# A change to a kernel

A Trainium2 kernel in raw Bass. Each change is traced through the code before it is run; then its result is given, and at the end why.

## The inputs

From the reference program:

~~~python
D_MODEL = 1024
BATCH = 1
SEQ = 2048
DEPTH = 1
DEC_BATCH = 8
DEC_SEQ = 4
PAST_LEN = 2048
PAGE_SIZE = 128
HEAD_DIM = 64
N_ATTN_HEADS = 8
ATTN_WIDTH = N_ATTN_HEADS * HEAD_DIM
CONV_WIDTH = D_MODEL - ATTN_WIDTH
CONV_KERNEL = 31
CONV_HIST = CONV_KERNEL - 1
IN_WIDTH = 3 * ATTN_WIDTH + 2 * CONV_WIDTH
DILATED_PATTERNS = ((128, 1), (512, 4), (2048, 16))
WINDOW_MAX = max(w for w, _ in DILATED_PATTERNS)
NUM_BUCKETS = 32
MAX_DISTANCE = WINDOW_MAX
D_FF = 4 * D_MODEL
N_MOD = 6
EPS = 1e-6
kernel_name = "hybrid_dilated_attn_conformer_conv_step"
_drawn_inputs = setup_inputs
def setup_inputs(seed: int = 0) -> dict:
    key = jax.random.key(seed)
    ks = jax.random.split(key, 24)
    f32 = jnp.float32
    winc = min(WINDOW_MAX, PAST_LEN)
    nrm = lambda k, shape, s: s * jax.random.normal(k, shape, f32)
    return {
        "x_prompt": nrm(ks[0], (BATCH, SEQ, D_MODEL), 1.0),
        "x_sample": nrm(ks[1], (DEC_BATCH, DEC_SEQ, D_MODEL), 1.0),
        "cache_k": nrm(ks[2], (DEPTH, DEC_BATCH, winc, N_ATTN_HEADS, HEAD_DIM), 1.0),
        "cache_v": nrm(ks[3], (DEPTH, DEC_BATCH, winc, N_ATTN_HEADS, HEAD_DIM), 1.0),
        "state_conv": nrm(ks[4], (DEPTH, DEC_BATCH, CONV_HIST, CONV_WIDTH), 0.5),
        "c_prompt": nrm(ks[5], (BATCH, D_MODEL), 1.0),
        "c_sample": nrm(ks[6], (DEC_BATCH, D_MODEL), 1.0),
        "rel_bias": nrm(ks[7], (NUM_BUCKETS, N_ATTN_HEADS), 0.5),
        "norm1_g": 1.0 + nrm(ks[8], (DEPTH, D_MODEL), 0.02),
        "norm2_g": 1.0 + nrm(ks[9], (DEPTH, D_MODEL), 0.02),
        "w_ada": nrm(ks[10], (DEPTH, D_MODEL, N_MOD * D_MODEL), 0.5 * D_MODEL ** -0.5),
        "b_ada": nrm(ks[11], (DEPTH, N_MOD * D_MODEL), 0.02),
        "w_in": nrm(ks[12], (DEPTH, D_MODEL, IN_WIDTH), D_MODEL ** -0.5),
        "q_norm_g": 1.0 + nrm(ks[13], (DEPTH, HEAD_DIM), 0.02),
        "k_norm_g": 1.0 + nrm(ks[14], (DEPTH, HEAD_DIM), 0.02),
        "conv_dw": nrm(ks[15], (DEPTH, CONV_KERNEL, CONV_WIDTH), CONV_KERNEL ** -0.5),
        "conv_dw_b": nrm(ks[16], (DEPTH, CONV_WIDTH), 0.02),
        "conv_ln_g": 1.0 + nrm(ks[17], (DEPTH, CONV_WIDTH), 0.02),
        "conv_ln_b": nrm(ks[18], (DEPTH, CONV_WIDTH), 0.02),
        "w_pw2": nrm(ks[19], (DEPTH, CONV_WIDTH, CONV_WIDTH), CONV_WIDTH ** -0.5),
        "w_o": nrm(ks[20], (DEPTH, D_MODEL, D_MODEL), D_MODEL ** -0.5),
        "w_ff1": nrm(ks[21], (DEPTH, D_MODEL, D_FF), D_MODEL ** -0.5),
        "w_ff2": nrm(ks[22], (DEPTH, D_FF, D_MODEL), D_FF ** -0.5),
    }
def setup_inputs(seed=0):
    import zlib
    import numpy as np
    out = dict(_drawn_inputs(seed))
    spreads = {}
    factors = {'rel_bias': 4.233,
     'norm1_g': 2.864,
     'norm2_g': 6.217,
     'q_norm_g': 30.769,
     'k_norm_g': 8.587,
     'conv_dw_b': 8.0,
     'conv_ln_g': 27.521,
     'conv_ln_b': 70.684}
    for name, (base, spread) in spreads.items():
        noise = np.random.default_rng([zlib.crc32(name.encode()), seed]).standard_normal(out[name].shape)
        drawn = base * np.exp(spread * noise) if base else spread * noise
        out[name] = jnp.asarray(drawn.astype(out[name].dtype))
    for name, factor in factors.items():
        out[name] = (out[name] * factor).astype(out[name].dtype)
    return out
~~~

## The kernel

This version passes the check below. Parts that the changes do not touch are left out, as marked.

~~~python
from contextlib import ExitStack
import numpy as np
import concourse.bass as bass
from concourse import mybir
F32 = mybir.dt.float32
F32R = mybir.dt.float32r
U32 = mybir.dt.uint32
I32 = mybir.dt.int32
ALU = mybir.AluOpType
ACT = mybir.ActivationFunctionType
AX = mybir.AxisListType
P = 128
# ... lines 13 to 15 left out
NT = SEQ // P
# ... lines 17 to 19 left out
H, DH = 8, 64
AW = H * DH
# ... lines 22 to 32 left out
EPS = 1e-6
# ... lines 34 to 40 left out
def rows_of(i):
    return P if i < NT else NS
# ... lines 43 to 79 left out
def build(nc, I, O):
# ... lines 81 to 98 left out
    with whole:
# ... lines 100 to 107 left out
        def keep(name, shape, dt=F32):
            return whole.enter_context(nc.sbuf_tensor(name, shape, dt))
# ... lines 110 to 148 left out
        def rsqrt(v, step, y, a, t):
            step(v.tensor_scalar(t.bitcast(U32), a.bitcast(U32), 1, None, ALU.logical_shift_right))
            step(v.tensor_scalar(y.bitcast(I32), t.bitcast(I32), -1.0, float(MAGIC), ALU.mult, ALU.add))
            for _ in range(3):
                step(v.scalar_tensor_tensor(out=t, in0=y, scalar=-0.5, in1=y, op0=ALU.mult, op1=ALU.mult))
                step(v.tensor_tensor(t, t, a, ALU.mult))
                step(v.scalar_tensor_tensor(out=y, in0=t, scalar=1.5, in1=y, op0=ALU.add, op1=ALU.mult))
# ... lines 156 to 165 left out
        with conv:
# ... lines 167 to 170 left out
            def cv(name, shape, dt=F32):
                return conv.enter_context(nc.sbuf_tensor(name, shape, dt))
# ... lines 173 to 191 left out
            def ff_load_up(sp, f, slot, half):
                src = I["w_ff1"][0, :, f * P:(f + 1) * P].rearrange("(k p) c -> p k c", p=P)
                sp.dma_start(ff_raw[:, slot, half * D:(half + 1) * D].rearrange("p (k c) -> p k c", k=KT), src).then_inc(ff_w_ld[slot], 16)
# ... lines 195 to 203 left out
            def load_qk_w(sp, k):
                sp.dma_start(w_ring4[:, k % 4], I["w_in"][0, k * P:(k + 1) * P, 0:2 * AW]).then_inc(qk_w_ld[k % 4], 16)
# ... lines 206 to 213 left out
            def fr(name, shape, dt=F32):
                return front.enter_context(nc.sbuf_tensor("vu_" + name, shape, dt))
# ... lines 216 to 225 left out
            ssq = fr("ssq", [P, NT + 1])
            rs_a = fr("rs_a", [P, 2])
            rs_t = fr("rs_t", [P, 2])
            z_ps = [front.enter_context(nc.psum_tensor(f"vu_z_ps{i}", [P, 512], F32)) for i in range(4)]
# ... lines 230 to 236 left out
            with ExitStack() as st:
                def sb(name, shape, dt=F32):
                    return st.enter_context(nc.sbuf_tensor(name, shape, dt))
                def ps(name, shape, dt=F32):
                    return st.enter_context(nc.psum_tensor(name, shape, dt))
# ... lines 242 to 286 left out
                rs_done, gain_done = sem("rs_done"), sem("gain_done")
# ... lines 288 to 292 left out
                with nc.Block() as block:
# ... lines 294 to 337 left out
                    def _(act):
# ... lines 339 to 365 left out
                        def square(i):
                            act.wait_ge(x_ld[i], 16)
                            if i == 0:
                                act.wait_ge(cT_pe, 1)
                                act.wait_ge(v0, 1)
                            else:
                                act.wait_ge(sq_done, 1)
                            act.activation(x_sq, x_in[:, i], ACT.Square, accum_out=ssq[:, i:i + 1]).then_inc(sq_done, 1)
                        def norm_x(i):
                            act.wait_ge(rs_done, 1)
# ... lines 376 to 413 left out
                    def _(pe):
# ... lines 415 to 419 left out
                        def partial(n):
# ... lines 421 to 423 left out
                            for half in range(2):
                                for j in range(4):
                                    k = 4 * half + j
                                    mm = pe.matmul(mod_ps[n % 2][32 * j:32 * j + 32, :], cT[:, k], w_ring[n % NW][:, k], start=half == 0, stop=half == 1)
# ... lines 428 to 442 left out
                        def table(g):
# ... lines 444 to 447 left out
                            if g < 3:
                                pe.matmul(tb_ps[g % 2][0:H, 0:RW], rel33[:], hotP[:, g * RW:(g + 1) * RW], start=True, stop=True).then_inc(tb_pe, 1)
# ... lines 450 to 484 left out
                    def _(v):
                        step = Chain(v, v0)
                        step(v.memset(ssq[:], 1.0))
                        step(v.memset(cT[:], 0.0))
                        v.wait_ge(sig_done, 1)
                        v.tensor_tensor(c_sb, c_sb, sig_c, ALU.mult).then_inc(silu_done, 1)
# ... lines 491 to 498 left out
                        for t in range(DS):
                            ins = v.tensor_scalar(pairE[:, :, :, t], relS[:].unsqueeze(1).to_broadcast([P, 4, H]), ownT[:, t:t + 1], None, ALU.mult)
                        step(ins)
                        v.sem_inc(rel_ready, 1)
# ... lines 503 to 505 left out
                        v.sem_inc(vec_done, 1)
                        def table(g):
                            v.wait_ge(tb_pe, g + 1)
                            if g < 3:
                                v.tensor_copy(biasB[:, g * RW:(g + 1) * RW], tb_ps[g % 2][0:H, 0:RW]).then_inc(tb_done, 1)
# ... lines 511 to 516 left out
                        def shifted(n):
# ... lines 518 to 520 left out
                            v.sem_inc(sel_d, 1)
# ... lines 522 to 535 left out
                        step(v.scalar_tensor_tensor(out=gain1[:], in0=modT[:, M_SC1:M_SC1 + 8, :], scalar=1.0,
                                                    in1=vecT[:, V_N1:V_N1 + 8].unsqueeze(2).to_broadcast([P, KT, 9]),
                                                    op0=ALU.add, op1=ALU.mult))
                        v.sem_inc(gain_done, 1)
                        v.wait_ge(sq_done, 2)
                        step(v.tensor_scalar(rs_a[:], ssq[:, 0:2], 1.0 / D, EPS, ALU.mult, ALU.add))
                        rsqrt(v, step, rstd1[:, 0:2], rs_a[:], rs_t[:])
                        v.sem_inc(rs_done, 1)
# ... lines 544 to 556 left out
            with ExitStack() as st:
                def sb(name, shape, dt=F32):
                    return st.enter_context(nc.sbuf_tensor("vu_" + name, shape, dt))
                def ps(name, shape, dt=F32):
                    return st.enter_context(nc.psum_tensor("vu_" + name, shape, dt))
# ... lines 562 to 566 left out
                v_sb = sb("v_sb", [P, 2, AW])
# ... lines 568 to 578 left out
                sq_done, rs_done = sm("sq_done"), sm("rs_done")
# ... lines 580 to 582 left out
                z_pe, hv = sm("z_pe"), sm("hv")
# ... lines 584 to 588 left out
                with nc.Block() as block:
                    @block.sync
                    def _(sp):
                        def load_x(i):
# ... lines 593 to 595 left out
                            sp.dma_start(x_in[0:rows_of(i), i % 2], src).then_inc(x_ld[i % 2], 16)
                        def load_q(d):
                            if d >= 4:
                                sp.wait_ge(q_pe, d - 3)
                            q, half = divmod(d, 2)
                            src = I["w_ada"][0, half * 4 * P:(half + 1) * 4 * P, 2 * D + q * QC:2 * D + (q + 1) * QC]
                            sp.dma_start(q_slot(d), src.rearrange("(k p) n -> p k n", p=P)).then_inc(q_ld[d % 4], 16)
                        def store_h(i):
# ... lines 604 to 606 left out
                            n = rows_of(i)
# ... lines 608 to 655 left out
                    def _(pool):
                        for i in (2, 5, 8):
                            pool.wait_ge(z_pe, NC * i)
                            copy_cache(pool, i // 3)
                        for h in range(H):
                            if h % 2 == 0:
                                pool.wait_ge(z_pe, NC * (9 + h // 2))
                            pool.dma_start(bias_d[h], brow_d[h:h + 1].to_broadcast([P, 3 * RW])).then_inc(rep_out, 16)
                        pool.wait_ge(rep_out, 16 * H)
                    @block.scalar
                    def _(act):
                        def square(i):
                            n = rows_of(i)
                            act.wait_ge(x_ld[i % 2], 16 * (i // 2))
                            act.activation(x_nrm[0:n], x_in[0:n, i % 2], ACT.Square, accum_out=ssq[0:n, i:i + 1]).then_inc(sq_done, 1)
                        def squares(i):
                            act.wait_ge(xt_pe, i)
                            act.wait_ge(x_nrmd, i)
                            square(i)
                            if i + 1 <= NT:
                                act.wait_ge(sq_done, i - 1)
                                square(i + 1)
                        def norm_x(i):
                            n = rows_of(i)
                            if i >= 2:
                                act.wait_ge(rs_done, i // 2)
# ... lines 682 to 693 left out
                        def split_hi(i):
                            n = rows_of(i)
                            act.wait_ge(h_done, i + 1)
                            if i >= 2:
                                act.wait_ge(z_pe, NC * (i - 1))
                                act.wait_ge(hs_out[i % 2], 32 * (i // 2))
                            act.activation(h_hi[:, i % 2, :, 0:n], h_full[:, :, 0:n], ACT.Copy).then_inc(hi_done, 1)
                        def outputs(i):
                            n = rows_of(i)
                            if i >= 2:
                                act.wait_ge(v_out[i % 2], 16 * (i // 2))
                            act.wait_ge(z_pe, 3 * i + 1)
                            act.activation(v_sb[0:n, i % 2], z_ps[(3 * i) % 4][0:n], ACT.Copy).then_inc(v_done, 1)
                            act.wait_ge(z_pe, 3 * i + 3)
                            if i >= 2:
                                act.wait_ge(glu_done, i - 1)
                            act.activation(gate[0:n, i % 2], z_ps[(3 * i + 2) % 4][0:n], ACT.Sigmoid).then_inc(gate_done, 1)
                        act.sem_inc(x_nrmd, 2)
                        act.sem_inc(h_done, 2)
                        act.sem_inc(hi_done, 2)
                        for i in range(2):
                            act.sem_inc(x_ld[i], 16)
# ... lines 716 to 733 left out
                    def _(v):
                        step = Chain(v, hv)
                        def split_lo(i):
                            n = rows_of(i)
# ... lines 738 to 740 left out
                        def modulate_sample():
                            v.wait_ge(xt_pe, NT + 1)
                            for k in range(KT):
                                view = h_full[:, k, 0:NS].rearrange("p (b t) -> p b t", t=DS)
                                step(v.tensor_tensor(view, xt_ps[:, k, 0:NS].rearrange("p (b t) -> p b t", t=DS),
                                                     gain1[:, k, 0:DB].unsqueeze(2).to_broadcast([P, DB, DS]), ALU.mult))
                                ins = v.tensor_tensor(view, view, modT[:, M_SH1 + k, 0:DB].unsqueeze(2).to_broadcast([P, DB, DS]), ALU.add)
                            ins.then_inc(h_done, 1)
                        def early(ops):
                            for s, j in ops:
# ... lines 751 to 756 left out
                                if j == TAPS - 1:
                                    step.need(step.last)
                                    v.sem_inc(dw_done, 1)
# ... lines 760 to 769 left out
                        def inverse(i):
                            m = min(2, NT + 1 - i)
                            v.wait_ge(sq_done, i + m - 2)
                            step(v.tensor_scalar(rstd1[:, i:i + m], ssq[:, i:i + m], 1.0 / D, EPS, ALU.mult, ALU.add))
                            step(v.tensor_copy(rs_a[:, 0:m], rstd1[:, i:i + m]))
                            rsqrt(v, step, rstd1[:, i:i + m], rs_a[:, 0:m], rs_t[:, 0:m])
                            v.sem_inc(rs_done, 1)
# ... lines 777 to 782 left out
                        v.sem_inc(lo_done, 2)
                        v.memset(gluT[:, :, 0:HIST], 0.0)
                        inverse(2)
                        for i in range(NT + 1):
                            n = rows_of(i)
# ... lines 788 to 793 left out
                            v.tensor_tensor(glu[0:n, i % 2], z_ps[(3 * i + 1) % 4][0:n], gate[0:n, i % 2], ALU.mult).then_inc(glu_done, 1)
# ... lines 795 to 818 left out
                        step(v.scalar_tensor_tensor(out=gain2[:], in0=modT[:, M_SC2:M_SC2 + 8, :], scalar=1.0,
                                                    in1=vecT[:, V_N2:V_N2 + 8].unsqueeze(2).to_broadcast([P, KT, 9]),
                                                    op0=ALU.add, op1=ALU.mult))
                    @block.tensor
                    def _(pe):
                        def turn_x(i):
                            n = rows_of(i)
# ... lines 826 to 831 left out
                        def products(i, columns):
                            n = rows_of(i)
                            pe.wait_ge(lo_done, i + 1)
                            for c in columns:
                                g = NC * i + c
                                if g >= 4:
                                    pe.wait_ge(glu_done, (g - 4) // 3 + 1)
                                z = z_ps[g % 4][0:n, :]
                                for k in range(KT):
                                    hi, lo = h_hi[:, i % 2, k, 0:n], h_lo[:, i % 2, k, 0:n]
                                    cols = slice(c * 512, (c + 1) * 512)
                                    pe.matmul(z, hi, w_hi[:, k, cols], start=k == 0, stop=False)
                                    pe.matmul(z, hi, w_lo[:, k, cols], start=False, stop=False)
                                    mm = pe.matmul(z, lo, w_hi[:, k, cols], start=False, stop=k == KT - 1)
                                mm.then_inc(z_pe, 1)
                        def turn_glu(i):
                            n = rows_of(i)
# ... lines 849 to 854 left out
                        def partial(q):
                            if q >= 1:
                                pe.wait_ge(sel_d, q)
                            for half in range(2):
                                d = 2 * q + half
                                pe.wait_ge(q_ld[d % 4], 16 * (d // 4 + 1))
                                for j in range(4):
                                    mm = pe.matmul(q_ps[32 * j:32 * j + 32, 0:QC], cT[:, 4 * half + j], q_slot(d)[:, j], start=half == 0, stop=half == 1)
# ... lines 863 to 881 left out
                        pe.sem_inc(xt_pe, 2)
                        pe.sem_inc(z_pe, NC)
                        products(1, (0,))
                        turn_hist(0)
                        partial(0)
                        products(1, (1,))
# ... lines 888 to 890 left out
                        products(1, (2,))
# ... lines 892 to 894 left out
                        for i in range(2, NT + 1):
# ... lines 896 to 899 left out
                            products(i, range(NC))
# ... lines 901 to 907 left out
            def right(name, shape):
                return first.enter_context(nc.sbuf_tensor(name, shape, F32, side="right"))
# ... lines 910 to 933 left out
            with ExitStack() as st:
                def sb(name, shape, dt=F32):
                    return st.enter_context(nc.sbuf_tensor("qk_" + name, shape, dt))
                def ps(name, shape, dt=F32):
                    return st.enter_context(nc.psum_tensor("qk_" + name, shape, dt))
# ... lines 939 to 941 left out
                w_hi = sb("w_hi", [P, KT, 2 * AW], F32R)
                w_lo = sb("w_lo", [P, KT, 2 * AW], F32R)
# ... lines 944 to 947 left out
                tile_at = [NT, NT - 1] + list(range(NT - 1))
                sqr = sb("sqr", [P, 2 * AW])
                nrm = sb("nrm", [P, 2, 2 * AW])
                kgain = sb("kgain", [P, DH])
                qgain = sb("qgain", [P, 1])
                ssq = sb("ssq", [P, 2 * H])
                rsq = sb("rsq", [P, 2, 2 * H])
                tmp = sb("tmp", [P, 2 * H])
# ... lines 956 to 958 left out
                z_ps = [ps(f"z_ps{i}", [P, 512]) for i in range(6)]
# ... lines 960 to 962 left out
                w_hid, w_lod, z_pe, hv, cv_d = sm("w_hi_done"), sm("w_lo_done"), sm("z_pe"), sm("hv"), sm("cv_done")
                sqr_done, red_done, z_free, nrm_done, t_pe, t_done = (
                    sm("sqr_done"), sm("red_done"), sm("z_free"), sm("nrm_done"), sm("t_pe"), sm("t_done"))
                k_out, t_out = [stored["k_out0"], stored["k_out1"]], [sm("t_out0"), sm("t_out1")]
                dw_done, dw_out, rs_done = sm("dw_done"), sm("dw_out"), sm("rs_done")
# ... lines 968 to 972 left out
                with nc.Block() as block:
                    @block.sync
                    def _(sp):
                        def load_h(u):
                            if u >= HB:
                                sp.wait_ge(z_pe, 2 * (u - HB + 1))
                            for part, tile in ((0, h_hi), (1, h_lo)):
                                sp.dma_start(tile[u % HB].bitcast(F32), hs_d[tile_at[u], part]).then_inc(h_ld[u % HB], 16)
                        def store_k(u):
                            sp.wait_ge(nrm_done, u + 1)
                            i = tile_at[u]
                            if i < NT:
                                sp.dma_start(O["new_k_prompt"][0, 0, i * P:(i + 1) * P].rearrange("t h d -> t (h d)"),
                                             nrm[:, u % 2, AW:]).then_inc(k_out[u % 2], 16)
                            else:
                                for b in range(DB):
                                    sp.dma_start(O["new_k_sample"][0, b, WINC - DS:WINC].rearrange("t h d -> t (h d)"),
                                                 nrm[DS * b:DS * b + DS, u % 2, AW:]).then_inc(k_out[u % 2], 16)
                        def store_t(u):
                            i = tile_at[u]
                            n = rows_of(i)
                            sp.wait_ge(t_done, u + 1)
                            c0 = int(i < NT)
                            sp.dma_start(qt_d[:, c0:4, i * P:i * P + n], qkT[:, u % 2, 0, c0:4, 0:n]).then_inc(t_out[u % 2], 16)
                            sp.dma_start(kt_d[:, c0:4, i * P:i * P + n], qkT[:, u % 2, 1, c0:4, 0:n]).then_inc(t_out[u % 2], 16)
                        load_h(2)
                        for k in range(4, KT):
                            sp.wait_ge(w_lod, k - 3)
                            load_qk_w(sp, k)
                        for half in range(2):
                            sp.dma_start(qgain[half * DH:(half + 1) * DH, :], I["q_norm_g"][0].rearrange("(d o) -> d o", o=1)).then_inc(gain_in, 16)
                        sp.dma_start(kgain[:], I["k_norm_g"].to_broadcast([P, DH])).then_inc(gain_in, 16)
                        for u in range(NT + 1):
                            if u + HB <= NT:
                                load_h(u + HB)
                            if u == 6:
                                for h in range(2):
                                    sp.dma_start(first_b[:, h:h + 1], bias_rows(h, 0, 1)).then_inc(first_in, 16)
                                for p in range(3):
                                    for src, dst in by_block(value_rows(0), p, first_v[:, p]):
                                        sp.dma_start(dst, src).then_inc(first_in, 16)
                            if u >= 1:
                                store_k(u - 1)
                            if u >= 3:
# ... lines 1017 to 1025 stand in the diff
                        sp.wait_ge(t_out[0], t_stored(NT + 2))
                        sp.wait_ge(t_out[1], t_stored(NT + 1))
                        sp.wait_ge(first_in, 16 * 8)
                    @block.gpsimd
                    def _(pool):
                        for i in (2, 5, 8):
                            pool.wait_ge(z_pe, 2 * i)
# ... lines 1033 to 1039 stand in the diff
                            if u == 0:
                                act.wait_ge(gain_set, 1)
                            act.wait_ge(t_pe, 2 * u + 1)
                            i = tile_at[u]
                            c0 = int(i < NT)
# ... lines 1045 to 1069 stand in the diff
                        for k in range(KT):
                            act.wait_ge(qk_w_ld[k % 4], 16 * (k // 4 + 1))
# ... lines 1072 to 1083 stand in the diff
                        def head_norms(u):
                            n = rows_of(tile_at[u])
                            v.wait_ge(sqr_done, u + 1)
                            ins = v.tensor_reduce(ssq[0:n], sqr[0:n].rearrange("p (h d) -> p h d", d=DH), AX.X, ALU.add)
                            ins.then_inc(red_done, 1)
                            v.wait_ge(red_done, u + 1)
                            step(v.tensor_scalar(ssq[0:n], ssq[0:n], 1.0 / DH, EPS, ALU.mult, ALU.add))
                            if u >= 2:
# ... lines 1092 to 1100 stand in the diff
                            v.wait_ge(w_hid, k + 1)
                            v.tensor_tensor(w_lo[:, k], w_ring4[:, k % 4], w_hi[:, k].bitcast(F32), ALU.subtract).then_inc(w_lod, 1)
                        v.wait_ge(gain_in, 16 * 3)
                        v.tensor_scalar(qgain[:], qgain[:], -float(DH) ** -0.5, None, ALU.mult).then_inc(gain_set, 1)
                        view = lambda t: t[:].rearrange("p c (b t) -> p c b t", t=DS)
                        for j in range(TAPS):
                            w = tapT[:, j * CC:(j + 1) * CC].unsqueeze(2).unsqueeze(3).to_broadcast([P, CC, DB, DS])
                            if j == 0:
                                step(v.tensor_tensor(view(dwS), gluS[:, :, :, j:j + DS], w, ALU.mult))
                                step(v.tensor_tensor(dwS[:], dwS[:], vecT[:, V_CB:V_CB + CC].unsqueeze(2).to_broadcast([P, CC, NS]), ALU.add))
                            else:
                                step(v.tensor_tensor(view(dwT), gluS[:, :, :, j:j + DS], w, ALU.mult))
# ... lines 1113 to 1130 stand in the diff
                                for k in range(KT):
                                    if u == 0 and c == 0:
                                        pe.wait_ge(w_lod, k + 1)
                                    hi, lo = h_hi[u % HB][:, k, 0:n], h_lo[u % HB][:, k, 0:n]
                                    cols = slice(c * 512, (c + 1) * 512)
                                    pe.matmul(z, hi, w_hi[:, k, cols], start=k == 0, stop=False)
                                    pe.matmul(z, hi, w_lo[:, k, cols], start=False, stop=False)
                                    mm = pe.matmul(z, lo, w_hi[:, k, cols], start=False, stop=k == KT - 1)
# ... lines 1139 to 1155 stand in the diff
            both.close()
            with ExitStack() as st:
                def sb(name, shape, dt=F32):
                    return st.enter_context(nc.sbuf_tensor("pa_" + name, shape, dt))
                def ps(name, shape, dt=F32):
                    return st.enter_context(nc.psum_tensor("pa_" + name, shape, dt))
                def sm(name):
                    return sem("pa_" + name)
                PAIRS = H // 2
                bias = sb("bias", [P, H - 2, 3, 2 * NB])
                first_b2 = sb("first_b2", [P, 2, 2, 2 * NB])
                qT = [first_q, sb("qT", [P, SEQ])]
                kT = [first_k, sb("kT", [P, SEQ])]
                vp = [first_v, sb("vp", [P, 3, NT, P])]
                def bias_of(h, p):
                    if h < 2:
                        return first_b2[:, h, p - 1] if p else first_b[:, h]
                    return bias[:, h - 2, p]
# ... lines 1174 to 1181 left out
                stat = sb("stat", [P, 3, NT, 2, H])
# ... lines 1183 to 1198 left out
                def turned(eng, u):
                    if by_act(u):
                        eng.wait_ge(ta_done, (u + 1) // 4)
                    else:
                        eng.wait_ge(tv_done, u + 1 - (u + 1) // 4)
                def tokens(p, t, prev):
# ... lines 1205 to 1207 left out
                    return slice(first, first + (count - 1) * d + 1, d)
# ... lines 1209 to 1213 left out
                with nc.Block() as block:
# ... lines 1215 to 1253 left out
                    def _(pool):
                        step = Chain(pool, cv_d)
                        def late_pair(i):
                            j, c = divmod(i, CC)
                            step(pool.tensor_scalar(tap_x[:], gluT[:, c, j + SEQ - LATE:j + SEQ], tap(j, c), None, ALU.mult))
# ... lines 1259 to 1263 left out
                        pool.sem_inc(dw_done, 1)
                    @block.tensor
                    def _(pe):
                        def scores(u):
# ... lines 1268 to 1271 left out
                            for hh in range(2):
                                if u >= 2:
                                    pe.wait_ge(s_done, 2 * (u - 2) + hh + 1)
                                part = slice(hh * DH, hh * DH + DH)
                                pe.matmul(s_ps(u, hh)[:, 0:(1 + prev) * NB], qT[b][part, tokens(p, t, 0)], kT[b][part, tokens(p, t, prev)],
                                          start=True, stop=True).then_inc(s_pe, 1)
                        def turn(u):
                            prev = has_prev(*units[u][1:3])
                            pe.wait_ge(e_done, 2 * u + 2)
                            if u >= 2:
                                turned(pe, u - 2)
# ... lines 1283 to 1286 left out
                        def weigh(u):
# ... lines 1288 to 1291 left out
                            turned(pe, u)
                            if u >= 1:
                                pe.wait_ge(oT_done, u)
                            for j in range(1 + prev):
                                for hh in range(2):
                                    part = slice(hh * DH, hh * DH + DH)
# ... lines 1298 to 1314 left out
                    def copy_turned(eng, u, copy, done):
                        cols = slice(0, (1 + has_prev(*units[u][1:3])) * NB)
# ... lines 1317 to 1321 left out
                    def _(v):
                        for u in range(N + 6):
                            if u < N:
                                hp, p, t = units[u]
                                prev = has_prev(p, t)
                                cols = slice(0, (1 + prev) * NB)
# ... lines 1328 to 1346 left out
                    def _(act):
                        for u in range(N + 6):
# ... lines 1349 to 1353 left out
                            if u < N:
                                hp, p, t = units[u]
                                cols = slice(0, (1 + has_prev(p, t)) * NB)
# ... lines 1357 to 1368 left out
        mx_stat = lent.enter_context(nc.sbuf_tensor("mx_stat", [P, NT, 3, 2, H], F32))
        mx_acc = lent.enter_context(nc.sbuf_tensor("mx_acc", [P, 2, 3, AW], F32))
        mx_dwt = lent.enter_context(nc.sbuf_tensor("mx_dwt", [P, 2, CC, P], F32))
        o_r = lent.enter_context(nc.sbuf_tensor("sa_o_r", [P, 2, DH], F32))
        with ExitStack() as st:
            def sb(name, shape, dt=F32):
                return st.enter_context(nc.sbuf_tensor("sa_" + name, shape, dt))
            def ps(name, shape, dt=F32):
                return st.enter_context(nc.psum_tensor("sa_" + name, shape, dt))
# ... lines 1378 to 1384 left out
            vn = sb("vn", [P, G, 2, 4, AW])
            vnew = sb("vnew", [DS, DB, AW])
# ... lines 1387 to 1389 left out
            mask = sb("mask", [P, H])
            probT = sb("probT", [P, 8, P])
            probN = sb("probN", [DS, P])
            o_m = sb("o_m", [P, AW])
# ... lines 1394 to 1403 left out
            S_KEYS = (slice(0, 512), slice(1024, 1536))
            S_NEW = (slice(512, 512 + DS), slice(1024 - DS, 1024))
            S_OF = (slice(0, SKEYS), slice(0, SKEYS), slice(1024 - DS, 1536))
# ... lines 1407 to 1409 left out
            with nc.Block() as block:
                @block.sync
                def _(sp):
# ... lines 1413 to 1433 left out
                    def store_o(g):
                        sp.wait_ge(o_done, g + 1)
                        for j in range(G):
                            b = G * g + j
                            sp.dma_start(os_d[DS * b:DS * b + DS].rearrange("t (h d) -> h t d", d=DH),
# ... lines 1439 to 1446 left out
                    sp.dma_start(wl_raw, I["w_o"][0, AW:D, :].rearrange("(k p) c -> p k c", p=P)).then_inc(wl_in, 16)
# ... lines 1448 to 1452 left out
                def _(pool):
# ... lines 1454 to 1456 left out
                    for c in range(4):
                        for hh in range(2):
                            part = slice(hh * DH, hh * DH + DH)
# ... lines 1460 to 1463 left out
                def _(pe):
# ... lines 1465 to 1492 left out
                    def values(g):
# ... lines 1494 to 1503 left out
                        for a in range(2):
# ... lines 1505 to 1509 left out
                            for m in range(4):
                                for j in range(G):
                                    part = slice(32 * j, 32 * j + 32)
                                    mm = pe.matmul(o_ps[part, :], probT[:, 4 * a + m, part], vn[:, j, a, m, :], start=a == 0 and m == 0, stop=a == 1 and m == 3)
                            if a == 0:
                                if g == 0:
                                    pe.wait_ge(b_in, 32)
                                for j in range(G):
                                    part = slice(32 * j, 32 * j + 32)
# ... lines 1519 to 1529 left out
                def _(v):
# ... lines 1531 to 1537 left out
                    def soften(g):
# ... lines 1539 to 1546 left out
                        v.sem_inc(s_read, 1)
                        step(v.tensor_reduce(mins[:, 3:4], mins[:, 0:3], AX.X, ALU.min))
                        v.sem_inc(s_min, 1)
# ... lines 1550 to 1553 left out
                        step(v.tensor_reduce(mins[:, 7:8], mins[:, 4:7], AX.X, ALU.add))
# ... lines 1555 to 1562 left out
                    def gather(g):
                        v.wait_ge(o_pe, g + 1)
                        step(v.scalar_tensor_tensor(out=o_m[:].rearrange("p (h d) -> p h d", d=DH), in0=o_ps[:].rearrange("p (h d) -> p h d", d=DH),
                                                    scalar=mins[:, 7:8], in1=mask[:].unsqueeze(2).to_broadcast([P, H, DH]), op0=ALU.mult, op1=ALU.mult))
                        v.tensor_reduce(o_r[:, g], o_m[:].rearrange("p (h d) -> p d h", d=DH), AX.X, ALU.add).then_inc(o_done, 1)
# ... lines 1568 to 1599 left out
        with ExitStack() as st:
            def sb(name, shape, dt=F32):
                return st.enter_context(nc.sbuf_tensor("mx_" + name, shape, dt))
            def ps(name, shape, dt=F32):
                return st.enter_context(nc.psum_tensor("mx_" + name, shape, dt))
# ... lines 1605 to 1613 left out
            least = sb("least", [P, NT, H])
            fac = sb("fac", [P, NT, 3, H])
            total = sb("total", [P, NT, H])
            o_n = sb("o_n", [P, AW])
# ... lines 1618 to 1636 left out
            z_ps = [ps(f"z_ps{i}", [P, 512]) for i in range(2)]
            h_ps = ps("h_ps", [P, KT, P])
            sems = ("fac_x w_hid w_lod wt_pe wt_d wf_pe wf_hi wf_lo gate_in fac_e fac_d dw_pe yn_d y_pe ya_d yg_d yf_d yhi_d ylo_d a_pe o_half o_d mhi_d mlo_d "
                    "z_pe upd_d x1_d_ sq_d rs2_d x1n_d h_pe h2_d_ mv_ x1q").split()
# ... lines 1641 to 1645 left out
            def fold(g):
                m, half = divmod(g, 2)
                return m, slice(half * 512, (half + 1) * 512)
            fold_ps = [f_ps, z_ps[0], z_ps[1]]
            with nc.Block() as block:
                @block.sync
                def _(sp):
                    def load_conv(i):
                        n = rows_of(i)
# ... lines 1655 to 1657 left out
                    def load_acc(i):
                        n = rows_of(i)
                        t = slice(i * P, i * P + n)
# ... lines 1661 to 1667 left out
                    def load_x(i):
                        n = rows_of(i)
                        t = slice(i * P, i * P + n)
# ... lines 1671 to 1684 left out
                    for i in range(2, NT + 1):
# ... lines 1686 to 1689 left out
                        if i == 10:
                            sp.wait_ge(S["wf_pe"], NF)
                            for u in range(2):
                                for half in range(2):
                                    ff_load_up(sp, half * (FF // P // 2) + u, u, half)
# ... lines 1695 to 1706 left out
                def _(pool):
                    def merge(i):
                        n = rows_of(i)
                        if i < NT:
# ... lines 1711 to 1713 left out
                            view = acc[:, i % 2].rearrange("p a (h d) -> p (a h) d", d=DH)
                            pool.tensor_tensor(view, view, fac[:, i].rearrange("p a h -> p (a h)").unsqueeze(2).to_broadcast([P, 3 * H, DH]),
                                               ALU.mult).then_inc(S["o_half"], 1)
# ... lines 1717 to 1726 left out
                    def residual(i):
                        n = rows_of(i)
# ... lines 1729 to 1743 left out
                def _(act):
                    def swish(i):
# ... lines 1746 to 1755 left out
                        if i >= 2:
                            act.wait_ge(S["z_pe"], 2 * (i - 1))
                        act.activation(m_hi[:, i % 2, 4:8, 0:n], y_a[:, :, 0:n], ACT.Copy).then_inc(S["yhi_d"], 1)
                    def split_mix(i):
                        n = rows_of(i)
                        act.wait_ge(S["a_pe"], i + 1)
                        if i >= 2:
                            act.wait_ge(S["z_pe"], 2 * (i - 1))
# ... lines 1764 to 1767 left out
                    def square(i):
                        n = rows_of(i)
                        act.wait_ge(S["x1_d_"], i + 1)
                        if i >= 1:
                            act.wait_ge(S["rs2_d"], i)
                            act.wait_ge(S["x1q"], i)
                        act.activation(x1_sq[0:n], x1[0:n, i % 2], ACT.Square, accum_out=rs2[0:n, 1:2]).then_inc(S["x1q"], 1)
# ... lines 1775 to 1811 left out
                def _(v):
# ... lines 1813 to 1816 left out
                    def layer_norm(i):
# ... lines 1818 to 1825 left out
                        v.tensor_scalar(y_n[0:n], dw_ps[0:n], mv[0:n, 0:1], ln[0:n, 1:2], ALU.subtract, ALU.mult).then_inc(S["yn_d"], 1)
                    def gate_y(i):
                        n = rows_of(i)
                        v.wait_ge(S["yg_d"], i + 1)
                        v.tensor_tensor(y_a[:, :, 0:n], y_a[:, :, 0:n], y_g[:, :, 0:n], ALU.mult).then_inc(S["yf_d"], 1)
# ... lines 1831 to 1834 left out
                    def update(i, c):
# ... lines 1836 to 1839 left out
                        v.wait_ge(S["z_pe"], 2 * i + c + 1)
                        v.tensor_tensor(upd[0:n, c * 512:(c + 1) * 512], z_ps[c][0:n], gate[0:n, c * 512:(c + 1) * 512], ALU.mult).then_inc(S["upd_d"], 1)
                    def second_norm(i):
# ... lines 1843 to 1848 left out
                        v.sem_inc(S["rs2_d"], 1)
# ... lines 1850 to 1853 left out
                    def norm2(i):
# ... lines 1855 to 1858 left out
                        v.tensor_scalar(x1n[0:n], x1[0:n, i % 2], rs2[0:n, 0:1], None, ALU.mult).then_inc(S["x1n_d"], 1)
# ... lines 1860 to 1869 left out
                    v.sem_inc(S["fac_e"], 1)
# ... lines 1871 to 1880 left out
                    v.sem_inc(S["fac_d"], 1)
# ... lines 1882 to 1917 left out
                def _(pe):
# ... lines 1919 to 1942 left out
                    def project(i, c):
# ... lines 1944 to 1959 left out
                        mm.then_inc(S["z_pe"], 1)
# ... lines 1961 to 2003 left out
        with ExitStack() as st:
            def sb(name, shape, dt=F32):
                return st.enter_context(nc.sbuf_tensor("ff_" + name, shape, dt))
            def ps(name, shape, dt=F32):
                return st.enter_context(nc.psum_tensor("ff_" + name, shape, dt))
# ... lines 2009 to 2125 left out
            def a_place(e):
                b, r = divmod(e, 8)
                j, t = divmod(r, 4)
                half, c = (((0, 0), (0, 1), (1, 1), (1, 0)) if is_plain(b) else ((0, 0), (1, 1), (0, 1), (1, 0)))[t]
# ... lines 2130 to 2163 left out
            with nc.Block() as block:
                @block.sync
                def _(sp):
                    def load_unit(U):
# ... lines 2168 to 2174 left out
                        else:
                            dst = ff_raw[:, U % 2].rearrange("p (f c) -> p f c", f=FB)
                            for half in range(2):
                                r0 = (half * (FF // P // 2) + 2 * blk) * P
                                src = I["w_ff2"][0, r0:r0 + 2 * P, (t - 2) * 512:(t - 1) * 512].rearrange("(f p) c -> p f c", p=P)
                                sp.dma_start(dst[:, 2 * half:2 * half + 2], src).then_inc(w_ld[U % 2], 16)
# ... lines 2181 to 2307 left out
                def _(act):
# ... lines 2309 to 2345 left out
                    def a_high(e):
# ... lines 2347 to 2355 left out
                        act.activation(z[t][:, 0:w], z[t][:, 0:w], ACT.Square).then_inc(sq_d, 1)
# ... lines 2357 to 2697 left out
    arrays, ins, outs = {}, {}, {}
# ... lines 2699 to 2702 left out
        ins[name] = nc.dram_tensor(f"in_{name}_dram", a.shape, mybir.dt.from_np(a.dtype), kind="ExternalInput").ap()
# ... lines 2704 to 2708 left out
~~~

## The check

Each version is built for the chip and then run in the instruction-level simulator with its race detector on. The run must end, and the outputs must be finite and agree with the reference within bounds. A version can fail by a data race, a semaphore race, a deadlock, NaN or inf, wrong values, a read of memory that it has not written, or a refusal by the build. The simulator fills memory that was never written with NaN and refuses most reads of bytes that still belong to an earlier tile.

## Change 1, to the kernel above

~~~diff
--- before.py
+++ after.py
@@ -1017,9 +1017,10 @@
                                 store_t(u - 3)
                         sp.wait_ge(dw_done, 1)
                         sp.dma_start(dw_d[:, :, SEQ:TOK], dwS[:]).then_inc(dw_out, 16)
+                        store_t(NT - 2)
+                        store_t(NT - 1)
                         store_k(NT)
-                        for u in range(NT - 2, NT + 1):
-                            store_t(u)
+                        store_t(NT)
                         sp.wait_ge(dw_out, 16)
                         sp.wait_ge(k_out[0], 16 * (8 + DB))
                         sp.wait_ge(k_out[1], 16 * 8)
@@ -1033,7 +1034,7 @@
                             copy_cache(pool, 3 + i // 3)
                     @block.scalar
                     def _(act):
-                        def turned(u):
+                        def turned_queries(u):
                             n = rows_of(tile_at[u])
                             if u >= 2:
                                 act.wait_ge(t_out[u % 2], t_stored(u))
@@ -1045,25 +1046,30 @@
                             act.activation(qkT[:, u % 2, 0, c0:4, 0:n], t_ps[:, 0, c0:4, 0:n], ACT.Copy, scale=qgain[:, 0:1])
                             if c0:
                                 act.activation(first_q[:, i * P:(i + 1) * P], t_ps[:, 0, 0], ACT.Copy, scale=qgain[:, 0:1])
+                        def turned_keys(u):
+                            n = rows_of(tile_at[u])
+                            i = tile_at[u]
+                            c0 = int(i < NT)
                             act.wait_ge(t_pe, 2 * u + 2)
                             if c0:
                                 act.activation(first_k[:, i * P:(i + 1) * P], t_ps[:, 1, 0], ACT.Copy)
                             act.activation(qkT[:, u % 2, 1, c0:4, 0:n], t_ps[:, 1, c0:4, 0:n], ACT.Copy).then_inc(t_done, 1)
+                        def square(u, half):
+                            n = rows_of(tile_at[u])
+                            if u >= 1 and half == 0:
+                                act.wait_ge(red_done, u)
+                            act.wait_ge(z_pe, 2 * u + half + 1)
+                            return act.activation(sqr[0:n, half * AW:(half + 1) * AW], z_ps[(2 * u + half) % 6][0:n], ACT.Square)
                         def squares(u):
+                            square(u, 0)
+                            square(u, 1).then_inc(sqr_done, 1)
+                        def scaled(u, heads=range(2 * H)):
                             n = rows_of(tile_at[u])
-                            if u >= 1:
-                                act.wait_ge(red_done, u)
-                            for half in range(2):
-                                act.wait_ge(z_pe, 2 * u + half + 1)
-                                ins = act.activation(sqr[0:n, half * AW:(half + 1) * AW], z_ps[(2 * u + half) % 6][0:n], ACT.Square)
-                            ins.then_inc(sqr_done, 1)
-                        def scaled(u):
-                            n = rows_of(tile_at[u])
-                            act.wait_ge(rs_done, u + 1)
+                            act.wait_ge(rs_done, u + 1 + heads.start // H)
                             if u >= 2:
                                 act.wait_ge(t_pe, 2 * (u - 1))
                                 act.wait_ge(k_out[u % 2], k_stored(u - 2))
-                            for h in range(2 * H):
+                            for h in heads:
                                 z = z_ps[(2 * u + h // H) % 6][0:n, h % H * DH:(h % H + 1) * DH]
                                 ins = act.activation(nrm[0:n, u % 2, h * DH:(h + 1) * DH], z, ACT.Copy, scale=rsq[0:n, u % 2, h:h + 1])
                             ins.then_inc(z_free, 1)
@@ -1072,12 +1078,21 @@
                             act.activation(w_hi[:, k], w_ring4[:, k % 4], ACT.Copy).then_inc(w_hid, 1)
                         squares(0)
                         for u in range(NT + 1):
-                            scaled(u)
-                            if u + 1 <= NT:
+                            if u < NT:
+                                scaled(u)
+                            else:
+                                square(NT, 1).then_inc(sqr_done, 1)
+                                scaled(NT, range(H))
+                            if u + 1 < NT:
                                 squares(u + 1)
+                            if u + 1 == NT:
+                                square(NT, 0).then_inc(sqr_done, 1)
                             if u >= 1:
-                                turned(u - 1)
-                        turned(NT)
+                                turned_queries(u - 1)
+                                turned_keys(u - 1)
+                        turned_queries(NT)
+                        scaled(NT, range(H, 2 * H))
+                        turned_keys(NT)
                     @block.vector
                     def _(v):
                         step, cstep = Chain(v, hv), Chain(v, cv_d)
@@ -1092,9 +1107,19 @@
                                 v.wait_ge(z_free, u - 1)
                             rsqrt(v, step, rsq[0:n, u % 2], ssq[0:n], tmp[0:n])
                             v.sem_inc(rs_done, 1)
+                        def half_norms(half):
+                            heads = slice(half * H, (half + 1) * H)
+                            v.wait_ge(sqr_done, NT + 1 + half)
+                            v.tensor_reduce(ssq[:, heads], sqr[:, half * AW:(half + 1) * AW].rearrange("p (h d) -> p h d", d=DH), AX.X, ALU.add).then_inc(red_done, 1)
+                            v.wait_ge(red_done, NT + 1 + half)
+                            step(v.tensor_scalar(ssq[:, heads], ssq[:, heads], 1.0 / DH, EPS, ALU.mult, ALU.add))
+                            if half == 0:
+                                v.wait_ge(z_free, NT - 1)
+                            rsqrt(v, step, rsq[:, NT % 2, heads], ssq[:, heads], tmp[:, heads])
+                            v.sem_inc(rs_done, 1)
                         def key_gain(u):
                             n = rows_of(tile_at[u])
-                            v.wait_ge(z_free, u + 1)
+                            v.wait_ge(z_free, u + 1 + u // NT)
                             k_rows = nrm[0:n, u % 2, AW:].rearrange("p (h d) -> p h d", d=DH)
                             v.tensor_tensor(k_rows, k_rows, kgain[0:n].unsqueeze(1).to_broadcast([n, H, DH]), ALU.mult).then_inc(nrm_done, 1)
                         for k in range(KT):
@@ -1113,18 +1138,22 @@
                                 step(v.tensor_tensor(dwS[:], dwS[:], dwT[:], ALU.add))
                         v.sem_inc(dw_done, 1)
                         for u in range(NT + 1):
-                            head_norms(u)
+                            if u < NT:
+                                head_norms(u)
+                            else:
+                                half_norms(0)
+                                half_norms(1)
                             for o in range(QK_OPS * u // (NT - 1), QK_OPS * min(u + 1, NT - 1) // (NT - 1)):
                                 late_op(v, cstep, o)
                             key_gain(u)
                         cstep.need(cstep.last)
                     @block.tensor
                     def _(pe):
-                        def products(u):
+                        def products(u, columns=range(2)):
                             n = rows_of(tile_at[u])
                             if u >= 2:
                                 pe.wait_ge(h_ld[u % HB], 32 * ((u - 2) // HB + 1))
-                            for c in range(2):
+                            for c in columns:
                                 if u >= 3 and c == 0:
                                     pe.wait_ge(z_free, u - 2)
                                 z = z_ps[(2 * u + c) % 6][0:n, :]
@@ -1139,17 +1168,26 @@
                                 mm.then_inc(z_pe, 1)
                         def turn_qk(u):
                             n = rows_of(tile_at[u])
-                            pe.wait_ge(nrm_done, u + 1)
+                            if u < NT:
+                                pe.wait_ge(nrm_done, u + 1)
                             if u >= 1:
                                 pe.wait_ge(t_done, u)
                             for half in range(2):
+                                if u == NT:
+                                    if half == 0:
+                                        pe.wait_ge(z_free, NT + 1)
+                                    else:
+                                        pe.wait_ge(nrm_done, NT + 1)
                                 for c in range(4):
                                     mm = pe.transpose(t_ps[:, half, c, 0:n], nrm[0:n, u % 2, (4 * half + c) * P:(4 * half + c + 1) * P], ident[0:n, 0:n])
                                 mm.then_inc(t_pe, 1)
-                        for u in range(NT + 1):
+                        for u in range(NT):
                             products(u)
                             if u >= 2:
                                 turn_qk(u - 2)
+                        products(NT, (0,))
+                        turn_qk(NT - 2)
+                        products(NT, (1,))
                         turn_qk(NT - 1)
                         turn_qk(NT)
             end_stage()
~~~

### Trace

1. The hunks, in order (NT = 16, H = 8, AW = 512; `tile_at[16]` is 14, so unit 16 has n = 128).
- Sync tail: `store_t(14)` and `store_t(15)` move ahead of `store_k(16)`; touches qkT, `t_out`, `k_out`.
- Scalar: `turned` splits into `turned_queries` and `turned_keys`; touches t_ps, qkT, first_q, first_k.
- Scalar: `squares` goes through `square(u, half)`; `scaled` takes `heads`; touches sqr, z_ps, nrm, rsq, and `sqr_done`, `rs_done`, `z_free`.
- Scalar loop: unit 16 is squared, scaled and turned by halves.
- Vector: new `half_norms`; `key_gain` waits for `u + 1 + u // NT`.
- Vector loop: unit 16 uses `half_norms(0)` and `half_norms(1)`.
- Tensor: `products` takes `columns`; `turn_qk(16)` has a wait per half; the tail interleaves the columns of unit 16 with turns.

2. Scalar order.
- Before the loop: `squares(0)`.
- u = 0: scaled(0), squares(1). u = 1: scaled(1), squares(2), turned(0). u = 8: scaled(8), squares(9), turned(7).
- u = 14: scaled(14), squares(15), turned(13).
- u = 15: scaled(15), square(16,0), turned(14).
- u = 16: square(16,1), scaled(16, heads 0..7), turned(15).
- After: turned_queries(16), scaled(16, heads 8..15), turned_keys(16).
For u below 16 the order of instructions is that of the old code.

3. Counts of `sqr_done`. Units 0 to 15 give one each, on the second half, so 16; square(16,0) makes 17 and square(16,1) makes 18. `v.wait_ge(sqr_done, NT + 1 + half)` asks for 17 and 18. `half_norms(0)` reads only `sqr[:, 0:512]`, which square(16,0) wrote. Does square(16,1) overwrite columns 512..1023 while unit 15's reduction still reads them? It has no `red_done` wait, but square(16,0) on the same in-order queue passed `act.wait_ge(red_done, u)` with 16, which head_norms(15) meets. Ordered.

4. `red_done` and `rs_done`. head_norms gives 16 of each; the halves make 17 and 18. `v.wait_ge(red_done, NT + 1 + half)` wants 17 and 18, each after its own reduction. That wait also covers the same-engine read-after-write on ssq, which the Trainium skill says the pipeline drain alone does not make safe. `scaled` waits `u + 1 + heads.start // H`: 17 for `range(8)`, 18 for `range(8, 16)`, and u + 1 for the default, whose start is 0.

5. Buffer rsq, slot 0. Its last reader before unit 16 is scaled(14). `v.wait_ge(z_free, NT - 1)` is 15, the count after scaled(14). half_norms(1) writes heads 8..15 of the slot while ScalarE may be reading heads 0..7: disjoint bytes. tmp and ssq belong to VectorE alone, and every instruction on them but the reduction goes through `step`; the reduction has its own wait. The slices are full height, right for n = 128, and no row is read unwritten.

6. `z_free`. scaled(0) to scaled(15) give 16; the halves of unit 16 give 17 and 18. `key_gain(15)` asks 16, since 15 // 16 is 0; `key_gain(16)` asks 18. `products` asks at most 14, at u = 16. All increments come from ScalarE, in order, so no count can be met by a different source.

7. PSUM z banks. Unit 16 uses z_ps[32 % 6 = 2] and z_ps[33 % 6 = 3], last held by unit 13. The wait for 14 in `products(NT, (0,))` covers scaled(13), hence both banks. The second call skips that wait because c is 1, but TensorE already passed it. While z_ps[3] is written, square(16,0) reads z_ps[2], a different bank. square(16,0) waits for `z_pe` 33 and square(16,1) for 34; products 0 to 15 give 32, then one per column. The repeated `h_ld` wait asks the same value again.

8. Slot 0 of nrm. Unit 16's first write waits for `t_pe` 30, which is turn_qk(14) finished, and `k_stored(14)`. The body of `k_stored` is left out, but its argument is unchanged and store_k(14) is issued at sync u = 15. The query transpose waits `z_free` 17: the last of eight in-order activations carries the increment. Can ScalarE's key writes meet the transpose's reads? Queries are columns 0..511, keys 512..1023. The key transpose waits `nrm_done` 17, given by key_gain(16), after `z_free` 18.

9. Bank use in t_ps. `turn_qk(16)` waits `t_done` 16 before writing either half, so turned(15) has read both. Then ScalarE reads the query half after `t_pe` 33, and in unit 16 TensorE writes the key half only after `nrm_done` 17, which follows that read. The subscript `t_ps[:, half, c, 0:n]` gives a half 4 × 128 fp32 = 2 KiB per partition if the free shape is 2 × 4 × 128. The declaration is left out, but unchanged code already lets ScalarE read the query half at `t_pe` 2u + 1 while the key half is transposed, and six z banks leave two. The halves are separate banks under that shape, and the change adds no new pairing.

10. Is there a cycle at the end? TensorE issues products(16,0), turn_qk(14), products(16,1), turn_qk(15), turn_qk(16).
- products(16,0): `z_free` 14, available early.
- turn_qk(14): `nrm_done` 15 follows scaled(14); `t_done` 14 follows turned(13) at scalar u = 14, which needs `t_pe` 28 from turn_qk(13).
- Scalar u = 15: scaled(15) needs `t_pe` 28; square(16,0) needs `z_pe` 33; turned(14) needs turn_qk(14).
- products(16,1), then square(16,1).
- VectorE: key_gain(15) needs `z_free` 16, half_norms(0) needs `sqr_done` 17, half_norms(1) needs 18. Square(16,1) stands before the first half-scale, so half_norms(1) waits for nothing later.
- turn_qk(15): `t_done` 15 and `nrm_done` 16, then turned(15) gives 16.
- turn_qk(16), query half: `z_free` 17 and `t_done` 16, both met. turned_queries(16) follows, then the second half-scale, key_gain(16), the key half and turned_keys(16).
It unwinds.

11. Sync side of the same chain. turned_queries(16) waits `t_out[0]` for `t_stored(16)`, which must include store_t(14). With the old tail, store_k(16) would block first on `nrm_done` 17, which now depends on turned_queries(16): a cycle. Does the new tail avoid it? store_t(14) needs `t_done` 15, store_t(15) needs 16, both before turned_queries(16) is reached; then store_k(16). `dw_done` is raised before VectorE's unit loop. Closed by `store_t(NT - 2)` standing before `store_k(NT)`. The store totals are unchanged, so the final waits hold.

12. qkT slot 0. turned_queries(16) holds the `t_out` wait; turned_keys(16) follows it on the same queue, and store_t(16) only starts at `t_done` 17, so no later store's increment can fill the count early. Each helper defines `i`, `c0` and `n` for itself. In VectorE's loop the late-op range at u = 16 starts above its end and is empty, as before.

13. No fault is found. The riskiest new access is the query transpose of unit 16 before the keys are scaled; it is closed by `pe.wait_ge(z_free, NT + 1)` on bytes that no later instruction writes. The riskiest wait, turned_queries(16) on `t_out[0]`, is closed by the moved store_t(14). The forecast is that the version passes.

Verdict before the run: it passes the check (chance of passing: 93 in 100).

### Result

The version passed the check. It also gave the right result on a Trainium2 chip.

## Why change 1 passed

A near version deadlocked:

~~~text
DeadlockException: Deadlock detected!
simulate(): machine quiescent with 14 timeline(s) still parked — deadlock:
  Core 0: DVE waits for ACT, ACT waits for SP, SP waits for DVE.
  Core 0: DVE is stuck at I-5442 (TensorTensor, kernel.py:1123): qk_z_free (Sem149) is 17 and must be >= 18. ACT I-4601 (Activation, kernel.py:1073) would add 1, but comes 11 instructions after I-4588, where ACT is stuck.
  Core 0: ACT is stuck at I-4588 (EventSemaphore, just before kernel.py:1045): qk_t_out0 (Sem153) is 224 and must be >= 256. SP I-4043 (DMACopy, kernel.py:996) would add 16, but comes 1 instruction after I-4041, where SP is stuck; 3 more instructions would add to it.
[cut]
~~~

From that version to this one:

~~~diff
--- before.py
+++ after.py
@@ -1018,7 +1018,8 @@
                         sp.wait_ge(dw_done, 1)
                         sp.dma_start(dw_d[:, :, SEQ:TOK], dwS[:]).then_inc(dw_out, 16)
+                        store_t(NT - 2)
+                        store_t(NT - 1)
                         store_k(NT)
-                        for u in range(NT - 2, NT + 1):
-                            store_t(u)
+                        store_t(NT)
                         sp.wait_ge(dw_out, 16)
                         sp.wait_ge(k_out[0], 16 * (8 + DB))
~~~

The place most likely to break is the sync tail. The change splits unit 16, so its keys are scaled by `scaled(NT, range(H, 2 * H))` only after `turned_queries(NT)`, which waits `act.wait_ge(t_out[u % 2], t_stored(u))`.

The near version puts `store_k(NT)` before the last stores. Its run shows the cycle. ACT is stuck just before the query activation with `qk_t_out0` at 224, needing 256: at 32 per unit, the seven even units 0 to 12 have stored and unit 14 has not. SP is held at I-4041, one instruction ahead of the first copy that would add to the count, and waits for DVE: that is `store_k(16)`, with its wait `sp.wait_ge(nrm_done, u + 1)`. DVE is stuck in `key_gain(16)` with `qk_z_free` at 17, needing the 18 that the second half-scale gives.

This version issues `store_t(NT - 2)` and `store_t(NT - 1)` before `store_k(NT)`. They need only `t_done` 15 and 16, both raised by ScalarE before it reaches `turned_queries(16)`, so SP passes them. In the kernel before the change all sixteen heads of unit 16 were scaled before `turned(NT)`, so `store_k(16)` did not depend on that wait. The deciding rule comes from the code: an in-order queue must not block on work that needs a later instruction of the same queue.

The trace in hindsight. One sentence is too broad: step 2 says that for u below 16 the order is that of the old code, but at u = 15 the old code squared both halves of unit 16, and the new code leaves square(16,1) to u = 16, as the step's own list shows. Nothing later rests on that sentence. Step 11 decided it: it said that with the old tail `store_k(16)` would block first on `nrm_done` 17, and closed the question with `store_t(14)` standing before it; the near run then showed that cycle. Recounted and agreeing: `z_free` 17 and 18, `z_pe` 33 and 34, `t_pe` 30, banks 2 and 3. Step 8 rested on the unprinted body of `k_stored`, step 9 on the unprinted shape of `t_ps`, and step 11 on the unprinted `t_stored`, whose value of 256 for unit 16 the message supplies. The pass shows no data race in the simulator, and the chip run gave the right result.

To carry over. When an engine's last unit is split so that one half waits for a store, check that the storing queue issues that store before any wait that needs the other half.
